# A change to a kernel

A Trainium2 kernel in raw Bass. Each change is traced through the code before it is run; then its result is given, and at the end why.

## The inputs

From the reference program:

~~~python
D_MODEL = 1024
BATCH = 1
SEQ = 128
DEPTH = 2
DEC_BATCH = 1
DEC_SEQ = 1024
PAST_LEN = 128
GRID_W = 64
EPS = 1e-6
D_A = 512
SHORT_K = 3
EMB_DIM = 33
FILT_ORDER = 64
DECAY_TARGET = 1e-2
FAST_DECAY_PCT = 0.3
SLOW_DECAY_PCT = 1.5
MIN_DECAY = math.log(DECAY_TARGET) / SLOW_DECAY_PCT
MAX_DECAY = math.log(DECAY_TARGET) / FAST_DECAY_PCT
N_HEADS_B = 8
Q_RANK = 256
KV_RANK = 256
NOPE_DIM = 64
ROPE_DIM = 32
V_DIM = 64
ROPE_BASE = 10000.0
D_B = N_HEADS_B * V_DIM
QK_DIM = NOPE_DIM + ROPE_DIM
ATTN_SCALE = 1.0 / math.sqrt(QK_DIM)
Q_BLOCK = 128
D_C = 1024
N_GROUPS_C = 8
G_C = D_C // N_GROUPS_C
N_EVEN = (DEPTH + 1) // 2
N_ODD = DEPTH // 2
IN_E = 4 * D_A + Q_RANK + KV_RANK + ROPE_DIM + D_B
SPLIT_E = [3 * D_A, 4 * D_A, 4 * D_A + Q_RANK, 4 * D_A + Q_RANK + KV_RANK, 4 * D_A + Q_RANK + KV_RANK + ROPE_DIM]
kernel_name = 'hybrid_hyena_mla_fnet_prefix_step'
~~~

The reference program's inputs, by name, type and shape:

~~~text
x_prompt: float32 [1, 128, 1024]
x_sample: float32 [1, 1024, 1024]
c: float32 [1, 1024]
cache_ckv: float32 [1, 1, 128, 256]
cache_krope: float32 [1, 1, 128, 32]
c_ctx: float32 [1024]
norm_g: float32 [2, 1024]
w_mod: float32 [2, 1024, 3072]
b_mod: float32 [2, 3072]
w_in_e: float32 [1, 1024, 3104]
conv_w: float32 [1, 3, 1536]
conv_b: float32 [1, 1536]
filt_w1: float32 [1, 33, 64]
filt_b1: float32 [1, 64]
filt_w2: float32 [1, 64, 64]
filt_b2: float32 [1, 64]
filt_w3: float32 [1, 64, 1024]
hyena_skip: float32 [1, 512]
q_norm_g: float32 [1, 256]
kv_norm_g: float32 [1, 256]
w_uq: float32 [1, 256, 768]
w_ukv: float32 [1, 256, 1024]
w_out_e: float32 [1, 1024, 1024]
w_in_o: float32 [1, 1024, 2048]
fnet_w: float32 [1, 8, 128, 128]
w_out_o: float32 [1, 1024, 1024]
final_g: float32 [1024]
~~~

## The kernel

This version passes the check below. Parts that the changes do not touch are left out, as marked.

~~~python
import math
from contextlib import ExitStack
import numpy as np
import concourse.bass as bass
from concourse import mybir
F32 = mybir.dt.float32
F32R = mybir.dt.float32r
ALU = mybir.AluOpType
ACT = mybir.ActivationFunctionType
P = 128
D = 1024
KT = D // P
LS, LP = 1024, 128
TOK = LS + LP
NT = TOK // P
PROMPT = NT - 1
CHUNKS = [(0, 512), (512, 512), (1024, 128)]
T3 = TOK // 3
EPS = 1e-6
DA = 512
CA = DA // P
BANDS = 16
EMB = 2 * BANDS + 1
FO = 64
HEADS, NOPE, ROPE, VD, RANK = 8, 64, 32, 64, 256
# ... lines 26 to 32 left out
HALF = LS // 2
NK = HALF // P
GROUPS = 8
FQ = HALF // 2 + 2
LAT = 2 * RANK + ROPE
R_BMOD, R_NG, R_CW, R_CB, R_SKIP, R_ALL = 0, 48, 64, 100, 112, 116
MAGIC = 1.5 * 2.0 ** 23
TWO_PI_HI = 6.28125
TWO_PI_LO = float(np.float32(2 * math.pi - 6.28125))
PI_IN = 3.1415925
def build(nc, T):
    ctx = ExitStack()
    with ctx:
        place = [0]
        def sb(name, width, also_rounded=False):
# ... lines 48 to 51 left out
        def sem(name):
            return ctx.enter_context(nc.semaphore(name))
        def sems(name, n):
            return [sem(f"{name}{i}") for i in range(n)]
        def split(ap, a):
            return ap.rearrange("p (a b) -> p a b", a=a)
        H, H_r = sb("H", 18432, True)
        H2 = 9216
        SCR, SCR_r = sb("SCR", 9600, True)
        WR, WR_r = sb("WR", 5120, True)
        KV, KV_r = sb("KV", 12544, True)
        WX, WX_r = sb("WX", 1024, True)
        KR_, VR = KV[:, 0:7424], KV[:, 7424:12544]
        bank = ctx.enter_context(nc.psum_tensor("bank", [P, 8, 512], F32))
        def banks(b, n, lo, hi):
            return bank[:, b:b + n, :].rearrange("p a n -> p (a n)")[:, lo:hi]
        ident = sb("ident", P)
        ones = sb("ones", P)
        half_neg = sb("half_neg", 2)
        vec_rows, cond_rows = WX[:, 0:P], WX[:, P:2 * P]
        col = sb("col", R_ALL)
# ... lines 73 to 75 left out
        LATS = sb("LATS", 2048)
        lat_g = LATS[:, 0:512]
        lat = [LATS[:, 512 * i:512 * (i + 1)] for i in (1, 2)]
        rope_t = split(LATS[:, 1536:2048], 2)
        rope_q = sb("rope_q", LS)
        kro = split(sb("kro", 10 * ROPE)[:, :], 10)
        krs = split(sb("krs", 8 * ROPE)[:, :], 8)
        krr = split(sb("krr", 10 * ROPE)[:, :], 10)
        fw1 = sb("fw1", FO)
        fw2 = sb("fw2", FO)
        fb = sb("fb", 2)
        fw3 = sb("fw3", 2 * DA)
        tp = split(sb("tp", 2 * P)[:, :], 2)
        tpi = split(sb("tpi", 2 * P)[:, :], 2)
# ... lines 90 to 93 left out
        rnorm = sb("rnorm", 2 * CA)
        amax = sb("amax", 2)
        nmax = sb("nmax", 2)
# ... lines 97 to 105 stand in the diff
        zz = H[:, H2:H2 + NK * 4 * DA].rearrange("p (k q n) -> p k q n", k=NK, q=4)
        yT = split(H[:, 0:KT * TOK], KT)
        y1T = split(SCR[:, 0:KT * TOK], KT)
# ... lines 109 to 116 left out
        vt = SCR[:, TOK:2 * TOK]
        x0 = SCR[:, 2 * TOK:3 * TOK]
        ga = SCR[:, 3 * TOK:4 * TOK]
# ... lines 120 to 135 stand in the diff
        sgate = SCR[:, TOK * 6:TOK * 7]
        vpair = split(SCR[:, TOK * 7:TOK * 7 + 10 * P], 10)
        w_raw = [split(SCR[:, 5 * TOK + 1024 * i:5 * TOK + 1024 * (i + 1)], KT) for i in range(3)]
        w_lo = [split(SCR_r[:, 5 * TOK + 1024 * i:5 * TOK + 1024 * (i + 1)], KT) for i in range(3)]
        w_hi = [split(m, KT) for m in (WX_r[:, :], WR_r[:, 0:1024], WR_r[:, 1024:2048])]
# ... lines 141 to 150 stand in the diff
        rtmp = WR[:, 1792:2176]
        fw = WR[:, 4096:4224]
# ... lines 153 to 173 left out
        yt = KR_[:, 5676:6828]
        cg = KR_[:, 6828:7084]
# ... lines 176 to 182 stand in the diff
        x_sq, x_rs, x_n = sem("x_sq"), sem("x_rs"), sem("x_n")
# ... lines 184 to 203 stand in the diff
        v_pair, pads_made = sem("v_pair"), sem("pads_made")
        s_mm, s_max, s_exp, p_norm = sem("s_mm"), sem("s_max"), sem("s_exp"), sem("p_norm")
# ... lines 206 to 213 left out
        csw_mm, csw_cp, u_mm, u_cp, gt_mm, gt_cp = (sem(n) for n in ("csw_mm", "csw_cp", "u_mm", "u_cp", "gt_mm", "gt_cp"))
        ab_mm, ab_e, ab_o = sem("ab_mm"), sem("ab_e"), sem("ab_o")
        y_mm, cd_cp, y_rel, y_done = sem("y_mm"), sem("cd_cp"), sem("y_rel"), sem("y_done")
# ... lines 217 to 236 left out
                    self.eng.wait_ge(self.s, self.i * self.per + self.n + self.k)
        @block.sync
# ... lines 239 to 244 stand in the diff
                src = T["x_prompt"] if t == PROMPT else T["x_sample"][t * P:(t + 1) * P, :]
                sp.dma_start(xs[:, t, :], src).then_inc(x_in[t], 16)
            sp.dma_start(w_lat_raw, T["w_lat"]).then_inc(wlat_in, 16)
            sp.dma_start(ckc, T["cache_ckv"]).then_inc(ckc_in, 16)
            with sp.Fori(1, 3) as i:
                for s in range(4):
                    src = T["w_mod"][bass.ds(i * 4 + s, 1)].rearrange("a p k n -> p a k n")
# ... lines 252 to 257 left out
            for d, s in smalls:
                sp.dma_start(d, s).then_inc(small_in, 16)
# ... lines 260 to 274 stand in the diff
                sp.dma_start(w_raw[j % 3].unsqueeze(1), src).then_inc(wr_in[j], 16)
            with sp.Fori(0, CA - 1) as i:
                for j, ahead, used in ((3, 0, 0), (4, 0, 1), (2, 1, 2), (0, 1, 3), (1, 1, 4)):
# ... lines 278 to 304 stand in the diff
                sp.dma_start(w_q[s], T["w_q"][s]).then_inc(wq_in[s], 16)
                sp.dma_start(w_k[s], T["w_k"][s]).then_inc(wq_in[s], 16)
            sp.dma_start(sgate, T["sp_g"][0]).then_inc(sg_in, 16)
# ... lines 308 to 317 left out
            for t in range(NT):
                src = T["x_prompt"] if t == PROMPT else T["x_sample"][t * P:(t + 1) * P, :]
# ... lines 320 to 330 left out
            with sp.Fori(1, GROUPS) as i:
                for j in range(2):
                    sp.wait_ge((u_mm, gt_mm)[j], i)
                    sp.dma_start(o_raw[j].unsqueeze(1), T["w_io"][j, bass.ds(i, 1)].rearrange("a p k n -> p a k n")).then_inc(ow_in[j], 16)
                    if j == 0:
                        sp.wait_ge(csw_mm, i)
                        sp.dma_start(fw.unsqueeze(1), T["fnet_w"][bass.ds(i, 1)].rearrange("a p n -> p a n")).then_inc(fw_in, 16)
# ... lines 338 to 344 stand in the diff
            for t in range(NT):
                sp.wait_ge(out_ready, t + 1)
# ... lines 347 to 354 stand in the diff
                for n, (l, r) in enumerate(pairs):
                    last = nc.tensor.matmul(out, l, r, start=(n == 0), stop=(n == len(pairs) - 1))
                return last
            def product3(out, pairs):
                return product(out, [(l[a], r[b]) for l, r in pairs for a, b in ((0, 0), (0, 1), (1, 0))])
            pe.wait_ge(consts_made, 3)
# ... lines 361 to 366 stand in the diff
                for s in range(4):
                    pe.wait_ge(wm_in[s], i * 16 + 16)
                    pe.wait_ge(mr_cp, i * 4 + (s + 1))
# ... lines 370 to 376 stand in the diff
                for ch, (_, width) in enumerate(CHUNKS):
                    tiles = range(4 * ch, 4 * ch + width // P)
# ... lines 379 to 418 left out
            with pe.Fori(0, CA) as c:
                for j in range(5):
# ... lines 421 to 429 left out
                    if j == 2:
                        pe.wait_ge(v_ready, c + 1)
                        for odd in range(2):
# ... lines 433 to 435 left out
                            last.then_inc((v_T6, v_T7)[odd], 1)
                        pe.wait_ge(v_rel6, c * 2 + 2)
# ... lines 438 to 467 stand in the diff
                if kt:
                    pe.wait_ge(k_cp, kt)
                for q in range(4):
                    last = product(bank[:, q, :], [(tf[s][:, q, n, :], sd[:, n + NK * (q // 2), q % 2, :]) for n in range(NK)])
# ... lines 472 to 477 stand in the diff
            pe.wait_ge(k_cp, NK)
            for q in range(2):
                nc.tensor.matmul(bank[:, q, :], tp[:, q, :], sd[:, PROMPT, q, :], start=True, stop=True)
# ... lines 481 to 496 stand in the diff
                if t >= 2:
                    pe.wait_ge(v_all_cp, t - 1)
                product(bank[:, 6 + t % 2, :], [(keysT[:, k, t * P:(t + 1) * P], w_v[:, k, :]) for k in range(2)]).then_inc(v_all_mm, 1)
# ... lines 500 to 509 left out
            with pe.Fori(0, HEADS // 2) as i:
                for s in range(2):
                    def project(s, steps):
                        for n in steps:
# ... lines 514 to 521 left out
                            wt, src, m = (w_q[s], cqT, P) if n < 3 else (w_k[s], keysT, NOPE)
# ... lines 523 to 525 left out
                    def scores(t):
# ... lines 527 to 529 left out
                        b0 = 3 * (t % 2)
# ... lines 531 to 602 left out
            pe.wait_ge(h_lo, 48)
# ... lines 604 to 609 stand in the diff
                                                                [m[:, k, T3 * n:T3 * (n + 1)] for m in hT]) for k in range(KT)])
# ... lines 611 to 627 left out
                for n in range(5):
                    if n >= 2:
                        pe.wait_ge(*((ab_e, g * 3 + n // 2) if n % 2 == 0 else (ab_o, g * 2 + 1)))
                    for m_ in range(2 if n < 4 else 1):
                        t = 2 * n + m_
                        if t < PROMPT:
                            odd, q = divmod(t, NK)
# ... lines 635 to 643 left out
                product(bank[:, 7, 0:P], [(ab[:, PROMPT, q * P:(q + 1) * P], tlp[:, q, :]) for q in range(2)]).then_inc(y_mm, 1)
            pe.wait_ge(y_rel, GROUPS + 1)
            out_product(1)
        @block.scalar
# ... lines 648 to 653 stand in the diff
                nc.scalar.activation(junk[l][t % 2], src[:, t, :], ACT.Square, accum_out=ssq[:, NT * l + t:NT * l + t + 1]).then_inc(x_sq, 1)
            def layer_input(l):
                for e in range(24):
                    ch, k = divmod(e, KT)
                    a, w = CHUNKS[ch]
                    grp = ch // 2
# ... lines 660 to 666 stand in the diff
                        act.wait_ge(h_full, 24 * l + e + 1)
                        nc.scalar.copy(hT[0][:, k, a:a + w], tmp).then_inc(h_hi, 1)
# ... lines 669 to 702 left out
            for t in range(NT + 1):
# ... lines 704 to 711 left out
                if t:
                    act.wait_ge(l_T, t + 1)
                    src = bank[:, 4 + (t - 1) % 2, :].rearrange("p (a k n) -> p a k n", a=2, k=2)
# ... lines 715 to 725 left out
            def hyena_input(c, last):
                for j, (dst, m0) in enumerate(((u1, 4), (vt, 8), (x0, 0))):
# ... lines 728 to 733 left out
                    act.wait_ge(d_mm, c * 5 + (j + 1))
                    if j == 1:
                        act.wait_ge(sp_v, c * 16 + 16)
# ... lines 737 to 743 stand in the diff
                act.wait_ge(v_T6, c * 2 + 2)
                nc.scalar.copy(vtm[:, PROMPT, bass.ds(c * P, P)], bank[:, 6, 0:P]).then_inc(v_rel6, 1)
# ... lines 746 to 753 left out
                nc.scalar.activation(split(gb, 3), bank[:, 0:3, 0:T3], ACT.Silu).then_inc(d_rel[4], 1)
                spill(c, xg_ready, 1, x0, "sp_x", sp_x)
                spill(c, d_rel[4], 2, gb, "sp_g", sp_g)
# ... lines 757 to 778 stand in the diff
            act.wait_ge(k_mm, NK + 1)
            act.wait_ge(z_made, NK)
# ... lines 781 to 785 left out
            with act.Fori(0, HEADS // 2) as i:
# ... lines 787 to 792 left out
                for s in range(2):
                    def exps(t):
                        act.wait_ge(s_max, i * 18 + (9 * s + t + 1))
                        b0 = 3 * (t % 2)
                        src, dst = (bank[:, b0:b0 + 3, 0:KS3], split(px[t % 2], 3)) if t < PROMPT else (bank[:, b0, 0:P], px[t % 2][:, 0:P])
# ... lines 798 to 819 left out
            def o_split_hi(j, g):
                act.wait_ge(ow_in[j], g * 16 + 16)
                nc.scalar.copy(o_hi[j], o_raw[j]).then_inc((uw_his, gw_his)[j], 1)
            o_split_hi(1, 0)
            o_split_hi(0, 0)
            def fourier(g, last):
                act.wait_ge(csw_mm, g + 1)
# ... lines 827 to 833 stand in the diff
                    nc.scalar.copy(ab[:, 2 * n:2 * n + 2, :], split(bank[:, 7, :], 2)).then_inc(ab_o, 1)
                if not last:
                    o_split_hi(1, g + 1)
# ... lines 837 to 848 stand in the diff
            link = Chain(dve, dve_done)
            tscal, stt, tt_ = nc.vector.tensor_scalar, nc.vector.scalar_tensor_tensor, nc.vector.tensor_tensor
            dve.wait_ge(vec_T, 1)
            dve.wait_ge(cond_made, 1)
            link(nc.vector.tensor_copy(col[:, :], bank[:, 7, 0:R_ALL]))
            def modulation():
                dve.wait_ge(mod_T, 1)
                nc.vector.tensor_tensor(modc, split(bank[:, 0, 0:96], 48), col[:, R_BMOD:R_BMOD + 48].unsqueeze(2).broadcast_to([P, 48, 2]),
                                        ALU.add).then_inc(mod_made, 1)
                dve.wait_ge(mod_made, 1)
                for l in range(2):
# ... lines 860 to 865 stand in the diff
                    tscal(dst[:, t, :], src[:, t, :], rstd[:, NT * l + t:NT * l + t + 1], None, ALU.mult).then_inc(x_n, 1)
            def layer_input(l):
# ... lines 868 to 874 stand in the diff
                    else:
                        dve.wait_ge(h_hi, 12 * l + e // 2 + 1)
                    tt_(hT[1][:, k, a:a + w], tmp, hT[0][:, k, a:a + w].bitcast(F32), ALU.subtract).then_inc(h_lo, 1)
# ... lines 878 to 908 left out
            def tap(dst, b, w, right):
                d, ps, r = split(dst, 3), bank[:, b:b + 3, 0:T3], int(right)
                add = lambda o, i: stt(o, i, w, o, ALU.mult, ALU.add)
# ... lines 912 to 919 left out
            def hyena_input(c, final):
# ... lines 921 to 927 stand in the diff
                        dve.wait_ge(d_rel[1], c + 1)
                        tt_(vt, vt, u1, ALU.mult).then_inc(v_ready, 1)
# ... lines 930 to 935 left out
            with dve.Fori(0, CA - 1) as c:
# ... lines 937 to 973 stand in the diff
                link(tt_(vp[:, 2:4, :], vs[:, 0:2, :], vs[:, 2:4, :], ALU.subtract))
                dve.wait_ge(kp_made, kt + 1)
# ... lines 976 to 986 left out
            tt_(yp[:, 0, :], kp[:, 0, :], kp[:, 1, :], ALU.subtract)
            tt_(yp[:, 1, :], kp[:, 2, :], kp[:, 3, :], ALU.add).then_inc(z_made, 1)
# ... lines 989 to 1001 stand in the diff
                    grp, h = divmod(n, 2)
                    if n:
                        dve.wait_ge(dg_mm, 4 * l + n)
                    for a in range(4):
                        last = tscal(diag[:, a, :], ident[:, :], modc[:, 24 * l + 16 + 4 * h + a, grp:grp + 1], None, ALU.mult)
                    last.then_inc(dg_made, 1)
# ... lines 1008 to 1014 stand in the diff
                nc.vector.tensor_copy(vpair, vall[:, :, bass.ds(i * P, P)]).then_inc(v_pair, 1)
# ... lines 1016 to 1029 left out
                for s in range(2):
                    def maxima(t):
                        dve.wait_ge(s_mm, i * 18 + (9 * s + t + 1))
                        b0, m = 3 * (t % 2), t % 2
                        src = bank[:, b0:b0 + 3, 0:KS3] if t < PROMPT else bank[:, b0, 0:P]
# ... lines 1035 to 1098 left out
            def o_split_lo(j, g):
                dve.wait_ge((uw_his, gw_his)[j], g + 1)
                tt_(o_lo[j], o_raw[j], o_hi[j].bitcast(F32), ALU.subtract).then_inc((uw_los, gw_los)[j], 1)
            o_split_lo(1, 0)
# ... lines 1103 to 1128 stand in the diff
            link.end(GROUPS)
            out_los(1)
# ... lines 1131 to 1135 left out
        def _(pool):
            link = Chain(pool, pool_done)
# ... lines 1138 to 1146 left out
            def row_norms(l):
                for t in range(NT):
                    a = NT * l + t
                    pool.wait_ge(x_sq, a + 1)
                    inverse_root(rstd[:, a:a + 1], ssq[:, a:a + 1], D, 1).then_inc(x_rs, 1)
            row_norms(0)
            for t in range(NT):
# ... lines 1154 to 1162 stand in the diff
                nc.gpsimd.tensor_tensor(kp[:, 0:2, :], ks[:, 0:2, :], ks[:, 2:4, :], ALU.add)
                nc.gpsimd.tensor_tensor(kp[:, 2:4, :], ks[:, 0:2, :], ks[:, 2:4, :], ALU.subtract).then_inc(kp_made, 1)
            pool.wait_ge(i_done, CA)
# ... lines 1166 to 1170 left out
def tables():
# ... lines 1172 to 1181 left out
    zs, ds = positions(LS)
# ... lines 1183 to 1247 left out
def kernel(**inputs):
# ... lines 1249 to 1252 left out
    T = {n: nc.dram_tensor(f"{n}_in", a.shape, F32, kind="ExternalInput").ap() for n, a in arrays.items()}
    for n, shape in OUTS.items():
        T[n] = nc.dram_tensor(f"{n}_out", shape, F32, kind="ExternalOutput").ap()
    for n in SPILLS:
        T[n] = nc.dram_tensor(f"{n}_rows", (CA, P, TOK), F32, kind="Internal").ap()
    T["sp_1"] = nc.dram_tensor("sp_1_rows", (NT, P, D), F32, kind="Internal").ap()
# ... lines 1259 to 1262 left out
~~~

## The check

Each version is built for the chip and then run in the instruction-level simulator with its race detector on. The run must end, and the outputs must be finite and agree with the reference within bounds. A version can fail by a data race, a semaphore race, a deadlock, NaN or inf, wrong values, a read of memory that it has not written, or a refusal by the build. The simulator fills memory that was never written with NaN and refuses most reads of bytes that still belong to an earlier tile. The race detector takes semaphore waits and drains, with what follows from them, as order. Queue order serves between TensorE's matmuls and transposes, except in the row-tile case below; on another engine it does not order a compute instruction's write after an earlier compute instruction's read, whatever the distance. It also counts as data races, when nothing orders them, two engines on one PSUM bank and 32-partition quadrant, reads included; two matmuls from different row tiles of one tiling mode into one bank and quadrant; and two Pool instructions in which different Q7 cores both read or both write the same 16 partitions, the cores being counted from each operand's start partition. A wait on an engine's compute instruction covers its earlier compute instructions. Most reads of SBUF or PSUM bytes last written under another tensor's name are refused, padding included.

## Change 1, to the kernel above

~~~diff
--- before.py
+++ after.py
@@ -97,9 +97,9 @@
         rsum = sb("rsum", 2)
         rinv = sb("rinv", 2)
         wm = [split(H[:, 4096 * i:4096 * (i + 1)], KT) for i in range(4)]
-        mod_rows = KR_[0:2, 0:6 * D]
+        mod_rows = KR_[64:66, 0:6 * D]
         hT = [split(H_r[:, a:a + KT * TOK], KT) for a in (0, H2)]
-        h_tmp = [KR_[:, 4132 + 512 * i:4644 + 512 * i] for i in range(4)]
+        h_tmp = [[KR_[:, a + 512 * i:a + 512 * (i + 1)] for i in range(4)] for a in (0, 4132)]
         w_lat_raw = split(VR[:, 0:KT * LAT], KT)
         w_lat = [split(WR_r[:, 768:5120], KT), split(KV_r[:, 7424:7424 + KT * LAT], KT)]
         sd = H[:, 0:NT * 2 * DA].rearrange("p (t s n) -> p t s n", t=NT, s=2)
@@ -120,16 +120,16 @@
         gb = SCR[:, 4 * TOK:5 * TOK]
         f_z = KR_[:, 4864:4864 + TOK]
         f_x = KR_[:, 6144:6144 + TOK]
-        f_r = SCR[:, 7 * TOK:8 * TOK]
+        f_r = KR_[:, 0:TOK]
         f_h = [split(SCR[:, 1024 * i:1024 * (i + 1)], 2) for i in range(2)]
-        f_abs = split(SCR[:, 2048:3072], 2)
-        f_mag = [split(SCR[:, 3072 + 1024 * i:4096 + 1024 * i], 2) for i in range(2)]
+        f_mag = [split(SCR[:, 2048 + 1024 * i:3072 + 1024 * i], 2) for i in range(2)]
+        norm_rows = WX[0:1, 0:2 * DA]
         ks = split(SCR[:, 0:2048], 4)
         vs = split(SCR[:, 2048:4096], 4)
         kp = split(SCR[:, 4096:6144], 4)
         vp = split(SCR[:, 6144:8192], 4)
-        yp = split(SCR[:, 8192:9216], 2)
-        ti = SCR[:, 0:8192].rearrange("p (k q n) -> p k q n", k=NK, q=4)
+        yp = split(WX[:, 0:1024], 2)
+        ti = [split(m, 4) for m in (WR[:, 0:2048], WR[:, 2048:4096], SCR[:, 0:2048], SCR[:, 2048:4096])]
         qT = [SCR[:, TOK * i:TOK * (i + 1)] for i in range(2)]
         px = [SCR[:, TOK * (2 + i):TOK * (3 + i)] for i in range(2)]
         pT = [split(SCR[:, TOK * (4 + i):TOK * (5 + i)], NT) for i in range(2)]
@@ -141,10 +141,10 @@
         o_raw = [split(WR[:, 1024 * i:1024 * (i + 1)], KT) for i in range(2)]
         o_lo = [split(WR_r[:, 1024 * i:1024 * (i + 1)], KT) for i in range(2)]
         o_hi = [split(WR_r[:, 1024 * i:1024 * (i + 1)], KT) for i in (2, 3)]
-        decay = split(WR[:, 0:NT * DA], NT)
+        decay = [WR[:, 2048 + DA * t:2048 + DA * (t + 1)] for t in range(6)] + [VR[:, 4608:5120], SCR[:, 8832:8832 + DA], WX[:, 0:DA]]
         tf = [WR[:, 2048 * i:2048 * (i + 1)].rearrange("p (q n k) -> p q n k", q=4, n=NK) for i in range(2)]
-        vf_in = [WR[:, TOK * i:TOK * (i + 1)] for i in range(2)]
-        xg_in = [WR[:, TOK * (2 + i):TOK * (3 + i)] for i in range(2)]
+        vf_in = [SCR[:, 4096 + TOK * i:4096 + TOK * (i + 1)] for i in range(2)]
+        xg_in = [SCR[:, 4096 + TOK * (2 + i):4096 + TOK * (3 + i)] for i in range(2)]
         w_v = split(WR[:, 0:1024], 2)
         w_q = [split(WR[:, 1024 + 256 * i:1280 + 256 * i], 2) for i in range(2)]
         w_k = [split(WR[:, 1536 + 128 * i:1664 + 128 * i], 2) for i in range(2)]
@@ -176,7 +176,7 @@
         tlp = split(KR_[:, 7084:7340], 2)
         consts_made = sem("consts_made")
         vec_in, small_in, wlat_in, ckc_in = sem("vec_in"), sem("small_in"), sem("wlat_in"), sem("ckc_in")
-        vec_T, cols_made, cond_made = sem("vec_T"), sem("cols_made"), sem("cond_made")
+        vec_T, cond_made = sem("vec_T"), sem("cond_made")
         wm_in, wm_used, mod_made = sems("wm_in", 4), sem("wm_used"), sem("mod_made")
         mr_cp, mod_T = sem("mr_cp"), sem("mod_T")
         x_in = sems("x_in", NT)
@@ -184,20 +184,20 @@
         x_T, h_full, h_hi, h_lo = sem("x_T"), sem("h_full"), sem("h_hi"), sem("h_lo")
         wl_hi, wl_lo = sem("wl_hi"), sem("wl_lo")
         l_mm, l_sq, l_rs, l_lat, l_T, l_cp = (sem(n) for n in ("l_mm", "l_sq", "l_rs", "l_lat", "l_T", "l_cp"))
-        kr_in, kr_rot, kr_T, kr_cp = sem("kr_in"), sem("kr_rot"), sem("kr_T"), sem("kr_cp")
-        st_ckv, st_kro = sem("st_ckv"), sem("st_kro")
-        wr_in, d_mm, d_mid, d_rel = sems("wr_in", 5), sem("d_mm"), sems("d_mid", 3), sems("d_rel", 5)
+        kr_rot, kr_T, kr_cp = sem("kr_rot"), sem("kr_T"), sem("kr_cp")
+        st_state = sem("st_state")
+        wr_in, d_mm, d_mid, d_rel = sems("wr_in", 5), sem("d_mm"), sem("d_mid"), sems("d_rel", 5)
         v_ready, v_T6, v_T7, v_rel6, v_rel7 = (sem(n) for n in ("v_ready", "v_T6", "v_T7", "v_rel6", "v_rel7"))
         xg_ready = sem("xg_ready")
         w_his, w_los = sem("w_his"), sem("w_los")
         sp_v, sp_x, sp_g = sem("sp_v"), sem("sp_x"), sem("sp_g")
         f_in, f_mm, f_red, f_sin = sem("f_in"), sem("f_mm"), sem("f_red"), sem("f_sin")
-        dec_in, fh_mm, fh_made, fh_abs, sd_made = (sem(n) for n in ("dec_in", "fh_mm", "fh_made", "fh_abs", "sd_made"))
-        nrm_mm, nrm_made = sem("nrm_mm"), sem("nrm_made")
+        dec_in, fh_mm, fh_made, fh_zero, sd_made = (sem(n) for n in ("dec_in", "fh_mm", "fh_made", "fh_zero", "sd_made"))
+        nrm_mm, nrm_made, nrm_cp, nrm_T, sd_diff, z_in = (sem(n) for n in ("nrm_mm", "nrm_made", "nrm_cp", "nrm_T", "sd_diff", "z_in"))
         tf_in = sems("tf_in", 2)
         k_mm, k_cp, v_mm, v_cp, kp_made, z_made = (sem(n) for n in ("k_mm", "k_cp", "v_mm", "v_cp", "kp_made", "z_made"))
         fh_mag = sem("fh_mag")
-        ti_in, vf_in_s, xg_in_s, i_mm, i_done = sem("ti_in"), sems("vfr", 2), sems("xgr", 2), sem("i_mm"), sem("i_done")
+        ti_in, vx_in, i_mm, i_done = sems("ti_in", 2), sems("vx_in", 2), sem("i_mm"), sem("i_done")
         wv_in, wq_in, v_all_mm, v_all_cp = sem("wv_in"), sems("wq_in", 2), sem("v_all_mm"), sem("v_all_cp")
         dg_made, dg_mm, gb_cp = sem("dg_made"), sem("dg_mm"), sem("gb_cp")
         pj_mm, pj_q, pj_k = sem("pj_mm"), sem("pj_q"), sem("pj_k")
@@ -239,6 +239,8 @@
         def _(sp):
             sp.dma_start(vec_rows[0:R_ALL, :], T["vecs"]).then_inc(vec_in, 16)
             sp.dma_start(cond_rows[0:16, :], T["cond"]).then_inc(vec_in, 16)
+            for d, src in ((fw1[0:EMB, :], T["f_w1"]), (fw2[0:FO, :], T["f_w2"]), (fb[0:FO, :], T["f_b"]), (f_z[0:EMB, :], T["zT"])):
+                sp.dma_start(d, src).then_inc(z_in, 16)
             for i in range(4):
                 sp.dma_start(wm[i], T["w_mod"][i]).then_inc(wm_in[i], 16)
             for t in range(NT):
@@ -260,15 +262,12 @@
             sp.wait_ge(x_T, 24)
             for j in range(3):
                 sp.dma_start(w_raw[j], T["w_in"][j, 0]).then_inc(wr_in[j], 16)
-            fsm = [(fw1[0:EMB, :], T["f_w1"]), (fw2[0:FO, :], T["f_w2"]), (fb[0:FO, :], T["f_b"]),
-                   (fw3[0:FO, :], T["f_w3"]), (tp, T["tp"]), (tpi, T["tpi"])]
+            fsm = [(fw3[0:FO, :], T["f_w3"]), (tp, T["tp"]), (tpi, T["tpi"])]
             for d, s in fsm:
                 sp.dma_start(d, s).then_inc(f_in, 16)
-            sp.wait_ge(h_lo, 24)
-            sp.dma_start(f_z[0:EMB, :], T["zT"]).then_inc(f_in, 16)
             sp.wait_ge(l_lat, NT)
-            sp.dma_start(T["state_ckv"], lat[PROMPT % 2][:, RANK:]).then_inc(st_ckv, 16)
-            sp.dma_start(T["state_krope"], kro[:, 9, :]).then_inc(st_kro, 16)
+            sp.dma_start(T["state_ckv"], lat[PROMPT % 2][:, RANK:]).then_inc(st_state, 16)
+            sp.dma_start(T["state_krope"], kro[:, 9, :]).then_inc(st_state, 16)
             def w_load(j, ahead, used, c):
                 src = T["w_in"][j, ahead:CA][bass.ds(c, 1)].rearrange("a p k n -> p a k n")
                 sp.wait_ge(d_mm, c * 5 + (used + 1))
@@ -278,27 +277,33 @@
                     w_load(j, ahead, used, i)
             for j, ahead, used in ((3, 0, 0), (4, 0, 1)):
                 w_load(j, ahead, used, CA - 1)
+            sp.wait_ge(l_lat, NT)
+            for a, b in ((0, 6), (6, 7), (7, 8)):
+                sp.dma_start(decay[a] if b == a + 1 else WR[:, 2048:5120], T["decay"][:, a:b, :].rearrange("p t n -> p (t n)")).then_inc(dec_in, 16)
+            sp.wait_ge(d_mm, 5 * CA - 1)
+            sp.dma_start(decay[PROMPT], T["decay"][:, PROMPT, :]).then_inc(dec_in, 16)
             sp.wait_ge(d_mm, 5 * CA)
-            sp.dma_start(decay, T["decay"]).then_inc(dec_in, 16)
-            sp.wait_ge(fh_abs, NT)
-            for s in range(2):
-                sp.dma_start(tf[s], T["tf"][s]).then_inc(tf_in[s], 16)
+            sp.dma_start(tf[0], T["tf"][0]).then_inc(tf_in[0], 16)
+            sp.wait_ge(fh_made, 4)
+            sp.dma_start(tf[1], T["tf"][1]).then_inc(tf_in[1], 16)
             for s in range(2):
                 sp.wait_ge(v_mm, s + 1)
                 sp.dma_start(tf[s], T["tf"][2 + s]).then_inc(tf_in[s], 16)
-            sp.wait_ge(v_mm, NK)
-            sp.wait_ge(sp_v, 16 * (CA + 1))
-            sp.wait_ge(sp_x, 16 * (CA + 1))
-            sp.wait_ge(sp_g, 16 * (CA + 1))
+            for s in range(2):
+                sp.wait_ge(v_mm, NK - 1 + s)
+                sp.dma_start(ti[s], T["ti"][:, s]).then_inc(ti_in[0], 16)
+            sp.wait_ge(z_made, NK + 1)
+            for s in (2, 3):
+                sp.dma_start(ti[s], T["ti"][:, s]).then_inc(ti_in[1], 16)
+            for m in (sp_v, sp_x, sp_g):
+                sp.wait_ge(m, 16 * (CA + 1))
             for c in range(2):
-                sp.dma_start(vf_in[c], T["sp_v"][c]).then_inc(vf_in_s[c], 16)
-                sp.dma_start(xg_in[c], T["sp_x"][c]).then_inc(xg_in_s[c], 16)
-            sp.wait_ge(z_made, NK + 1)
-            sp.dma_start(ti, T["ti"]).then_inc(ti_in, 16)
+                sp.dma_start(vf_in[c], T["sp_v"][c]).then_inc(vx_in[c], 16)
+                sp.dma_start(xg_in[c], T["sp_x"][c]).then_inc(vx_in[c], 16)
             for c in range(2, CA):
                 sp.wait_ge(i_done, c - 1)
-                sp.dma_start(vf_in[c % 2], T["sp_v"][c]).then_inc(vf_in_s[c % 2], 16)
-                sp.dma_start(xg_in[c % 2], T["sp_x"][c]).then_inc(xg_in_s[c % 2], 16)
+                sp.dma_start(vf_in[c % 2], T["sp_v"][c]).then_inc(vx_in[c % 2], 16)
+                sp.dma_start(xg_in[c % 2], T["sp_x"][c]).then_inc(vx_in[c % 2], 16)
             sp.wait_ge(i_done, CA)
             sp.dma_start(w_v, T["w_v"]).then_inc(wv_in, 16)
             for s in range(2):
@@ -338,7 +343,7 @@
             sp.wait_ge(gt_mm, GROUPS)
             for h in range(2):
                 sp.dma_start(wo_raw[1][:, :, 512 * h:512 * (h + 1)], T["w_oo"][:, :, 512 * h:512 * (h + 1)]).then_inc(wo_in[h], 16)
-            sp.wait_ge(y_done, GROUPS)
+            sp.wait_ge(y_done, GROUPS + 1)
             for t in range(NT):
                 sp.dma_start(xo[:, t, :], T["sp_1"][t]).then_inc(x_in[t], 16)
             sp.dma_start(fgb, T["final_g"].partition_broadcast(P)).then_inc(fg_in, 16)
@@ -347,8 +352,7 @@
                 dst = T["y_prompt"] if t == PROMPT else T["y_sample"][t * P:(t + 1) * P, :]
                 sp.dma_start(dst, xo[:, t, :]).then_inc(st_out, 16)
             sp.wait_ge(st_out, 16 * NT)
-            sp.wait_ge(st_ckv, 16)
-            sp.wait_ge(st_kro, 16)
+            sp.wait_ge(st_state, 32)
         @block.tensor
         def _(pe):
             def product(out, pairs):
@@ -361,6 +365,13 @@
             pe.wait_ge(vec_in, 32)
             nc.tensor.transpose(bank[:, 7, 0:R_ALL], vec_rows[0:R_ALL, :], ident[0:R_ALL, 0:R_ALL])
             nc.tensor.transpose(bank[:, 7, P:P + 16], cond_rows[0:16, :], ident[0:16, 0:16]).then_inc(vec_T, 1)
+            pe.wait_ge(z_in, 64)
+            for layer, (w, rows) in enumerate(((fw1, EMB), (fw2, FO))):
+                if layer:
+                    pe.wait_ge(f_sin, 1)
+                for n, (a, width) in enumerate(CHUNKS):
+                    last = nc.tensor.matmul(bank[0:FO, 4 + n, 0:width], w[0:rows, :], f_z[0:rows, a:a + width], start=True, stop=True)
+                last.then_inc(f_mm, 1)
             pe.wait_ge(cond_made, 1)
             pe.sem_inc(mr_cp, 4)
             with pe.Fori(0, 3) as i:
@@ -370,7 +381,7 @@
                     product(bank[0:2, s, :], [(cond[:, k, :], wm[s][:, k, :]) for k in range(KT)]).then_inc(wm_used, 1)
             pe.wait_ge(mr_cp, 16)
             for n in range(48):
-                last = nc.tensor.transpose(bank[:, 0, 2 * n:2 * n + 2], mod_rows[:, n * P:(n + 1) * P], ident[0:2, 0:2])
+                last = nc.tensor.transpose(bank[:, 0, 2 * n:2 * n + 2], mod_rows[:, n * P:(n + 1) * P], ident[64:66, 64:66])
             last.then_inc(mod_T, 1)
             def layer_input_T(l, src):
                 e = 0
@@ -438,30 +449,28 @@
                         nc.tensor.transpose(bank[:, 6, 0:P], vt[:, LS:TOK], ident[:, :]).then_inc(v_T6, 1)
             pe.wait_ge(d_rel[4], CA + 1)
             pe.wait_ge(d_rel[3], CA + 1)
-            pe.wait_ge(f_in, 16 * 7)
-            for n, (a, w) in enumerate(CHUNKS):
-                last = nc.tensor.matmul(bank[0:FO, n, 0:w], fw1[0:EMB, :], f_z[0:EMB, a:a + w], start=True, stop=True)
-            last.then_inc(f_mm, 1)
-            pe.wait_ge(f_sin, 1)
-            for n, (a, w) in enumerate(CHUNKS):
-                last = nc.tensor.matmul(bank[0:FO, n, 0:w], fw2[0:FO, :], f_z[0:FO, a:a + w], start=True, stop=True)
-            last.then_inc(f_mm, 1)
+            pe.wait_ge(f_in, 48)
             pe.wait_ge(f_sin, 2)
+            pe.wait_ge(v_rel6, 2 * CA + 1)
+            pe.wait_ge(v_rel7, CA + 1)
+            def magnitude_sums(t):
+                pe.wait_ge(fh_mag, t + 1)
+                for j in range(2):
+                    last = nc.tensor.matmul(bank[0:1, 6 + t // PROMPT, :], ones[:, 0:1], f_mag[t % 2][:, j, :],
+                                            start=(t in (0, PROMPT) and j == 0), stop=(t >= PROMPT - 1 and j == 1))
+                last.then_inc(nrm_mm, 1)
             for t in range(NT):
                 if t >= 3:
                     pe.wait_ge(fh_made, t - 2)
                 for j in range(2):
                     last = nc.tensor.matmul(bank[:, 2 * (t % 3) + j, :], f_z[0:FO, t * P:(t + 1) * P], fw3[0:FO, j * DA:(j + 1) * DA], start=True, stop=True)
                 last.then_inc(fh_mm, 1)
-            pe.wait_ge(fh_abs, NT)
-            pe.wait_ge(v_rel6, 2 * CA + 1)
-            for w in range(2):
-                for c in range(CA):
-                    last = nc.tensor.matmul(bank[:, 6, w * CA + c:w * CA + c + 1], f_abs[:, w, c * P:(c + 1) * P], ones[:, 0:1], start=True, stop=True)
-            last.then_inc(nrm_mm, 1)
+                if t:
+                    magnitude_sums(t - 1)
+            magnitude_sums(PROMPT)
+            pe.wait_ge(fh_made, NT)
             pe.wait_ge(sd_made, NT)
-            pe.wait_ge(nrm_made, 1)
-            pe.wait_ge(v_rel7, CA + 1)
+            pe.wait_ge(sd_diff, NT)
             for kt in range(NK):
                 s = kt % 2
                 pe.wait_ge(tf_in[s], 16 * (kt // 2 + 1))
@@ -472,6 +481,12 @@
                 last.then_inc(k_mm, 1)
                 if kt:
                     pe.wait_ge(v_cp, kt)
+                else:
+                    pe.wait_ge(nrm_cp, 1)
+                    for n in range(2 * CA):
+                        last = nc.tensor.transpose(bank[:, 7, n:n + 1], norm_rows[:, n * P:(n + 1) * P], ident[0:1, 0:1])
+                    last.then_inc(nrm_T, 1)
+                    pe.wait_ge(nrm_made, 1)
                 for q in range(4):
                     last = product(bank[:, 4 + q, :], [(tf[s][:, q, n, :], vtm[:, n + NK * (q // 2), :]) for n in range(NK)])
                 last.then_inc(v_mm, 1)
@@ -481,16 +496,28 @@
             for q in range(2):
                 last = nc.tensor.matmul(bank[:, 2 + q, :], tp[:, q, :], vtm[:, PROMPT, :], start=True, stop=True)
             last.then_inc(k_mm, 1)
+            def inverse(c, kts):
+                b0 = (4, 0)[c % 2]
+                for odd in range(2):
+                    for kt in kts:
+                        for q in range(2):
+                            nc.tensor.matmul(bank[:, b0 + odd, :], zz[:, kt, 2 * odd + q, c * P:(c + 1) * P], ti[kt][:, 2 * odd + q, :],
+                                             start=(kt == 0 and q == 0), stop=(kt == NK - 1 and q == 1))
+                if kts[-1] == NK - 1:
+                    product(bank[:, b0 + 2, 0:P], [(yp[:, q, c * P:(c + 1) * P], tpi[:, q, :]) for q in range(2)]).then_inc(i_mm, 1)
+            pe.wait_ge(v_cp, NK)
+            pe.wait_ge(z_made, NK - 1)
+            pe.wait_ge(ti_in[0], 32)
+            inverse(0, (0, 1))
+            pe.wait_ge(k_cp, NK + 1)
+            inverse(1, (0, 1))
             pe.wait_ge(z_made, NK + 1)
-            pe.wait_ge(ti_in, 16)
-            for c in range(CA):
-                if c >= 2:
-                    pe.wait_ge(i_done, c - 1)
-                b0 = 3 * (c % 2)
-                for odd in range(2):
-                    product(bank[:, b0 + odd, :], [(zz[:, kt, 2 * odd + q, c * P:(c + 1) * P], ti[:, kt, 2 * odd + q, :])
-                                                   for kt in range(NK) for q in range(2)])
-                product(bank[:, b0 + 2, 0:P], [(yp[:, q, c * P:(c + 1) * P], tpi[:, q, :]) for q in range(2)]).then_inc(i_mm, 1)
+            pe.wait_ge(ti_in[1], 32)
+            inverse(0, (2, 3))
+            inverse(1, (2, 3))
+            for c in range(2, CA):
+                pe.wait_ge(i_done, c - 1)
+                inverse(c, range(NK))
             pe.wait_ge(i_done, CA)
             pe.wait_ge(wv_in, 16)
             for t in range(10):
@@ -604,6 +631,7 @@
             pe.wait_ge(tl_in, 48)
             pe.sem_inc(gt_cp, 1)
             pe.sem_inc(y_rel, 1)
+            pe.sem_inc(y_done, 1)
             with pe.Fori(0, GROUPS) as g:
                 def third(j, n):
                     return product3(bank[:, 3 * j + n, 0:T3], [([m[j][:, k, :] for m in (o_hi, o_lo)],
@@ -648,6 +676,9 @@
         def _(act):
             act.wait_ge(vec_T, 1)
             nc.scalar.activation(cond.rearrange("p k g -> p g k"), split(bank[:, 7, P:P + 16], 2), ACT.Silu).then_inc(cond_made, 1)
+            for n in range(2):
+                act.wait_ge(f_red, n + 1)
+                nc.scalar.activation(f_z[0:FO, :], f_x[0:FO, :], ACT.Sin).then_inc(f_sin, 1)
             def square(l, t, src):
                 if t >= 2:
                     act.wait_ge(x_sq, NT * l + t - 1)
@@ -660,7 +691,7 @@
                     act.wait_ge(x_T, 24 * l + e + 1)
                     if e >= 4:
                         act.wait_ge(h_lo, 24 * l + e - 3)
-                    tmp = h_tmp[e % 4][:, 0:w]
+                    tmp = h_tmp[l][e % 4][:, 0:w]
                     nc.scalar.activation(tmp, bank[:, 1 + e % 6, 0:w], ACT.Identity, scale=gsc[:, 8 * l + k, grp:grp + 1],
                                          bias=modc[:, 24 * l + k, grp:grp + 1]).then_inc(h_full, 1)
                     if e % 2 == 0:
@@ -737,7 +768,7 @@
                     if j == 2:
                         act.wait_ge(sp_x, c * 16 + 16)
                     nc.scalar.activation(split(dst, 3), bank[:, 3 * (j % 2):3 * (j % 2) + 3, 0:T3], ACT.Identity, scale=col[:, bass.ds(c + (R_CW + 12 + m0), 1)],
-                                         bias=col[:, bass.ds(c + (R_CB + m0), 1)]).then_inc(d_mid[j], 1)
+                                         bias=col[:, bass.ds(c + (R_CB + m0), 1)]).then_inc(d_mid, 1)
                 for odd in range(2):
                     act.wait_ge((v_T6, v_T7)[odd], c * (2 - odd) + 1)
                     nc.scalar.copy(vtm[:, NK * odd:NK * (odd + 1), bass.ds(c * P, P)], split(bank[:, 6 + odd, :], NK)).then_inc((v_rel6, v_rel7)[odd], 1)
@@ -757,22 +788,21 @@
             with act.Fori(0, CA - 1) as c:
                 hyena_input(c, False)
             hyena_input(CA - 1, True)
-            for n in range(2):
-                act.wait_ge(f_red, n + 1)
-                nc.scalar.activation(f_z[0:FO, :], f_x[0:FO, :], ACT.Sin).then_inc(f_sin, 1)
-            act.wait_ge(sp_x, 16 * (CA + 1))
-            act.wait_ge(sp_g, 16 * (CA + 1))
             for t in range(NT):
                 act.wait_ge(fh_made, t + 1)
                 if t >= 2:
-                    act.wait_ge(fh_abs, t - 1)
+                    act.wait_ge(nrm_mm, t - 1)
                 nc.scalar.activation(f_mag[t % 2], f_h[t % 2], ACT.Abs).then_inc(fh_mag, 1)
+            act.wait_ge(nrm_mm, NT)
+            act.wait_ge(fh_made, NT)
+            nc.scalar.copy(split(norm_rows, 2), bank[0:1, 6:8, :]).then_inc(nrm_cp, 1)
             for kt in range(NK):
                 act.wait_ge(k_mm, kt + 1)
                 if kt:
                     act.wait_ge(z_made, kt)
                 else:
                     act.wait_ge(sd_made, NT)
+                    act.wait_ge(sd_diff, NT)
                 nc.scalar.copy(ks, bank[:, 0:4, :]).then_inc(k_cp, 1)
                 act.wait_ge(v_mm, kt + 1)
                 nc.scalar.copy(vs, bank[:, 4:8, :]).then_inc(v_cp, 1)
@@ -827,7 +857,10 @@
                 nc.scalar.copy(csw[:, :], bank[:, 7, 0:256]).then_inc(csw_cp, 1)
                 act.wait_ge(u_mm, g + 1)
                 nc.scalar.copy(split(uT, 3), bank[:, 0:3, 0:T3]).then_inc(u_cp, 1)
+                if not last:
+                    o_split_hi(0, g + 1)
                 act.wait_ge(gt_mm, g + 1)
+                act.wait_ge(y_done, g + 1)
                 nc.scalar.activation(split(sg, 3), bank[:, 3:6, 0:T3], ACT.Silu).then_inc(gt_cp, 1)
                 for n in (1, 3):
                     act.wait_ge(ab_mm, g * 5 + (n + 1))
@@ -837,12 +870,10 @@
                 act.wait_ge(y_mm, g + 1)
                 nc.scalar.copy(cd[:, 0, :], bank[:, 2, 0:FQ])
                 nc.scalar.copy(cd[:, 1, :], bank[:, 6, 0:FQ]).then_inc(cd_cp, 1)
-                if not last:
-                    o_split_hi(0, g + 1)
             with act.Fori(0, GROUPS - 1) as g:
                 fourier(g, False)
             fourier(GROUPS - 1, True)
-            act.wait_ge(y_done, GROUPS)
+            act.wait_ge(y_done, GROUPS + 1)
             out_his(1, residual_square(1, xo))
         @block.vector
         def _(dve):
@@ -860,6 +891,15 @@
                     last = stt(gsc[:, 8 * l:8 * l + 8, :], modc[:, 24 * l + 8:24 * l + 16, :], 1.0,
                                col[:, R_NG + 8 * l:R_NG + 8 * l + 8].unsqueeze(2).broadcast_to([P, KT, 2]), ALU.add, ALU.mult)
                 last.then_inc(mod_made, 1)
+            dve.wait_ge(z_in, 64)
+            for n in range(2):
+                dve.wait_ge(f_mm, n + 1)
+                link(tscal(f_x[0:FO, :], banks(4, 3, 0, TOK)[0:FO], fb[0:FO, n:n + 1], None, ALU.add))
+                link(tscal(f_r[0:FO, :], f_x[0:FO, :], 1.0 / (2 * math.pi), MAGIC, ALU.mult, ALU.add))
+                link(tscal(f_r[0:FO, :], f_r[0:FO, :], MAGIC, None, ALU.subtract))
+                link(stt(f_x[0:FO, :], f_r[0:FO, :], -TWO_PI_HI, f_x[0:FO, :], ALU.mult, ALU.add))
+                link(stt(f_x[0:FO, :], f_r[0:FO, :], -TWO_PI_LO, f_x[0:FO, :], ALU.mult, ALU.add))
+                tscal(f_x[0:FO, :], f_x[0:FO, :], PI_IN, -PI_IN, ALU.min, ALU.max).then_inc(f_red, 1)
             def normalise(l, dst, src):
                 for t in range(NT):
                     dve.wait_ge(x_rs, NT * l + t + 1)
@@ -868,7 +908,7 @@
                 for e in range(24):
                     ch, k = divmod(e, KT)
                     a, w = CHUNKS[ch]
-                    tmp = h_tmp[e % 4][:, 0:w]
+                    tmp = h_tmp[l][e % 4][:, 0:w]
                     if e % 2:
                         dve.wait_ge(h_full, 24 * l + e + 1)
                         link(nc.vector.tensor_copy(hT[0][:, k, a:a + w], tmp))
@@ -921,7 +961,7 @@
                 link.loop(c, 3)
                 for j, (dst, m0) in enumerate(((u1, 4), (vt, 8), (x0, 0))):
                     w_split_lo(j + 1, c)
-                    dve.wait_ge(d_mid[j], c + 1)
+                    dve.wait_ge(d_mid, c * 3 + (j + 1))
                     link(tap(dst, 3 * (j % 2), col[:, bass.ds(c + (R_CW + m0), 1)], False))
                     tap(dst, 3 * (j % 2), col[:, bass.ds(c + (R_CW + 24 + m0), 1)], True).then_inc(d_rel[j], 1)
                     if j == 1:
@@ -937,37 +977,25 @@
                 hyena_input(c, False)
             hyena_input(CA - 1, True)
             link.end(CA)
-            for n in range(2):
-                dve.wait_ge(f_mm, n + 1)
-                link(tscal(f_x[0:FO, :], bank[0:FO, 0:3, :].rearrange("p a n -> p (a n)")[:, 0:TOK], fb[0:FO, n:n + 1], None, ALU.add))
-                link(tscal(f_r[0:FO, :], f_x[0:FO, :], 1.0 / (2 * math.pi), MAGIC, ALU.mult, ALU.add))
-                link(tscal(f_r[0:FO, :], f_r[0:FO, :], MAGIC, None, ALU.subtract))
-                link(stt(f_x[0:FO, :], f_r[0:FO, :], -TWO_PI_HI, f_x[0:FO, :], ALU.mult, ALU.add))
-                link(stt(f_x[0:FO, :], f_r[0:FO, :], -TWO_PI_LO, f_x[0:FO, :], ALU.mult, ALU.add))
-                tscal(f_x[0:FO, :], f_x[0:FO, :], PI_IN, -PI_IN, ALU.min, ALU.max).then_inc(f_red, 1)
             dve.wait_ge(sp_v, 16 * (CA + 1))
             dve.wait_ge(sp_x, 16 * (CA + 1))
-            link(nc.vector.memset(f_abs, 0.0))
-            dve.wait_ge(dec_in, 16)
-            for t in range(NT):
-                w = int(t == PROMPT)
+            dve.wait_ge(dec_in, 64)
+            for t in range(NT):
                 dve.wait_ge(fh_mm, t + 1)
                 if t >= 2:
                     dve.wait_ge(sd_made, t - 1)
-                b = 2 * (t % 3)
-                tt_(f_h[t % 2][:, 0, :], bank[:, b, :], decay[:, t, :], ALU.mult)
-                link_made = tt_(f_h[t % 2][:, 1, :], bank[:, b + 1, :], decay[:, t, :], ALU.mult)
-                link_made.then_inc(fh_made, 1)
-                dve.wait_ge(fh_mag, t + 1)
-                link(tt_(f_abs[:, w, :], f_mag[t % 2][:, 0, :], f_abs[:, w, :], ALU.add))
-                last = tt_(f_abs[:, w, :], f_mag[t % 2][:, 1, :], f_abs[:, w, :], ALU.add)
+                    dve.wait_ge(fh_mag, t - 1)
+                    dve.wait_ge(sd_diff, t - 1)
+                b, f = 2 * (t % 3), f_h[t % 2]
+                tt_(f, bank[:, b:b + 2, :], decay[t].unsqueeze(1).broadcast_to([P, 2, DA]), ALU.mult).then_inc(fh_made, 1)
+                dve.wait_ge(fh_made, t + 1)
                 if t in (0, PROMPT):
-                    link(last)
-                    last = nc.vector.memset(f_h[t % 2][0:1, 1, :], 0.0)
-                last.then_inc(fh_abs, 1)
-                dve.wait_ge(fh_abs, t + 1)
-            dve.wait_ge(nrm_mm, 1)
-            nc.vector.reciprocal(rnorm[:, :], bank[:, 6, 0:2 * CA]).then_inc(nrm_made, 1)
+                    dve.wait_ge(fh_mag, t + 1)
+                    nc.vector.memset(f[0:1, 1, :], 0.0).then_inc(fh_zero, 1)
+                    dve.wait_ge(fh_zero, 1 + t // PROMPT)
+                tt_(sd[:, t, 1, :], f[:, 0, :], f[:, 1, :], ALU.subtract).then_inc(sd_diff, 1)
+            dve.wait_ge(nrm_T, 1)
+            nc.vector.reciprocal(rnorm[:, :], bank[:, 7, 0:2 * CA]).then_inc(nrm_made, 1)
             for kt in range(NK):
                 dve.wait_ge(v_cp, kt + 1)
                 tt_(vp[:, 0:2, :], vs[:, 0:2, :], vs[:, 2:4, :], ALU.add)
@@ -989,13 +1017,12 @@
             for c in range(CA):
                 s = c % 2
                 vf = vf_in[s]
-                dve.wait_ge(vf_in_s[s], 16 * (c // 2 + 1))
-                dve.wait_ge(xg_in_s[s], 16 * (c // 2 + 1))
+                dve.wait_ge(vx_in[s], 32 * (c // 2 + 1))
                 link(tscal(vf, vf, col[:, R_SKIP + c:R_SKIP + c + 1], None, ALU.mult))
                 dve.wait_ge(i_mm, c + 1)
                 for odd in range(2):
-                    stt(vf[:, odd:LS:2], bank[:, 3 * s + odd, :], rnorm[:, c:c + 1], vf[:, odd:LS:2], ALU.mult, ALU.add)
-                link(stt(vf[:, LS:TOK], bank[:, 3 * s + 2, 0:P], rnorm[:, CA + c:CA + c + 1], vf[:, LS:TOK], ALU.mult, ALU.add))
+                    stt(vf[:, odd:LS:2], bank[:, 4 - 4 * s + odd, :], rnorm[:, c:c + 1], vf[:, odd:LS:2], ALU.mult, ALU.add)
+                link(stt(vf[:, LS:TOK], bank[:, 4 - 4 * s + 2, 0:P], rnorm[:, CA + c:CA + c + 1], vf[:, LS:TOK], ALU.mult, ALU.add))
                 tt_(yT[:, c, :], vf, xg_in[s], ALU.mult).then_inc(i_done, 1)
             def gate_rows(l):
                 for n in range(4):
@@ -1008,7 +1035,7 @@
                     dve.wait_ge(dg_mm, 4 * l + n + 1)
                     nc.vector.tensor_copy(gateb[:, grp, h * 512:(h + 1) * 512], bank[:, 6, :]).then_inc(gb_cp, 1)
             dve.wait_ge(i_done, CA)
-            dve.wait_ge(st_ckv, 16)
+            dve.wait_ge(st_state, 32)
             gate_rows(0)
             with dve.Fori(0, HEADS // 2) as i:
                 link.loop(i, 2 * (3 + 2 * NT))
@@ -1103,26 +1130,26 @@
             o_split_lo(0, 0)
             def fourier(g, final):
                 link.loop(g, 2)
+                if not final:
+                    o_split_lo(0, g + 1)
                 for n in (0, 2, 4):
                     dve.wait_ge(ab_mm, g * 5 + (n + 1))
                     w = 2 if n < 4 else 1
                     nc.vector.tensor_copy(ab[:, 2 * n:2 * n + w, :], split(bank[:, 6, 0:256 * w], w)).then_inc(ab_e, 1)
+                if not final:
+                    o_split_lo(1, g + 1)
                 dve.wait_ge(cd_cp, g + 1)
                 for q in range(2):
                     tt_(tt[:, 2 * q, :], bank[:, q, 0:FQ], cd[:, q, :], ALU.add)
                     last = tt_(tt[:, 2 * q + 1, :], bank[:, q, 0:FQ], cd[:, q, :], ALU.subtract)
                 link(last)
                 tt_(y1T[:, bass.ds(g, 1), LS:TOK].rearrange("p a n -> p (a n)"), bank[:, 7, 0:P], sg[:, LS:TOK], ALU.mult).then_inc(y_rel, 1)
-                if not final:
-                    o_split_lo(1, g + 1)
                 n = HALF // 2
                 tt_(yt[:, 0:n + 1], tt[:, 0, 0:n + 1], tt[:, 2, 0:n + 1], ALU.add)
                 tt_(yt[:, 2 * n:n:-1], tt[:, 1, 0:n], tt[:, 3, 0:n], ALU.subtract)
                 tt_(yt[:, 2 * n + 1:3 * n + 1], tt[:, 1, 1:n + 1], tt[:, 3, 1:n + 1], ALU.add)
                 link(tt_(yt[:, 4 * n - 1:3 * n:-1], tt[:, 0, 1:n], tt[:, 2, 1:n], ALU.subtract))
                 tt_(y1T[:, bass.ds(g, 1), 0:LS].rearrange("p a n -> p (a n)"), yt[:, 0:LS], sg[:, 0:LS], ALU.mult).then_inc(y_done, 1)
-                if not final:
-                    o_split_lo(0, g + 1)
             with dve.Fori(0, GROUPS - 1) as g:
                 fourier(g, False)
             fourier(GROUPS - 1, True)
@@ -1154,9 +1181,10 @@
                 pool.wait_ge(l_sq, t + 1)
                 inverse_root(rstd2[:, 2 * t:2 * t + 2], ssq2[:, 2 * t:2 * t + 2], RANK, 2).then_inc(l_rs, 1)
             for t in range(NT):
-                pool.wait_ge(fh_abs, t + 1)
-                nc.gpsimd.tensor_tensor(sd[:, t, 0, :], f_h[t % 2][:, 0, :], f_h[t % 2][:, 1, :], ALU.add)
-                nc.gpsimd.tensor_tensor(sd[:, t, 1, :], f_h[t % 2][:, 0, :], f_h[t % 2][:, 1, :], ALU.subtract).then_inc(sd_made, 1)
+                pool.wait_ge(fh_made, t + 1)
+                if t in (0, PROMPT):
+                    pool.wait_ge(fh_zero, 1 + t // PROMPT)
+                nc.gpsimd.tensor_tensor(sd[:, t, 0, :], f_h[t % 2][:, 0, :], f_h[t % 2][:, 1, :], ALU.add).then_inc(sd_made, 1)
             pool.wait_ge(sp_g, 16 * (CA + 1))
             for kt in range(NK):
                 pool.wait_ge(k_cp, kt + 1)
~~~

### Trace

1. The diff in order:
   - `mod_rows` moves to partitions 64:66. `h_tmp` gets a per-layer base (0 or 4132). `f_r` goes to KR_ 0:1152, `f_mag` to SCR 2048:4096, and `norm_rows` and `yp` to WX.
   - `ti` becomes two WR and two SCR tiles. `decay` is scattered. `vf_in`/`xg_in` move to SCR 4096:8704.
   - Semaphores `z_in`, `st_state`, `fh_zero`, `sd_diff`, `nrm_cp`, `nrm_T` and `vx_in` appear; `d_mid` becomes single.
   - SP loads filter inputs first, decay in four DMAs, and tf/ti earlier.
   - The PE filter layers run first, on banks 4-6. Magnitude sums use banks 6/7, and `inverse` uses banks 4-6 and 0-2.
   - ACT and DVE follow. Pool keeps only the sum half of `sd`.
   - The Fourier splits move, and `y_done` gains a PE increment.

2. Early filter. Four DMAs give `z_in` 64, awaited by PE and DVE. Layer 0 writes banks 4, 5 and 6 (512, 512, 128) and sets `f_mm` 1. DVE reads them through `banks(4, 3, 0, TOK)`, and `f_red` 1 releases the Sin. Is `f_z` overwritten while PE reads it? ACT's write follows `f_red` 1, hence `f_mm` 1. PE's second layer waits `f_sin` 1, after DVE has read the banks. The second `f_x` write follows `f_mm` 2, hence `f_sin` 1, so ACT's read is done. No cycle exists: DVE, ACT and PE alternate.

3. Does the early `f_z` (KR_ 4864:6016, partitions 0:64) survive? `mod_rows` spans columns 0:6144 but only partitions 64:66. Layer 0's `h_tmp` is 0:2048, and layer 1's 4132:6180 comes long after `fh_mm`. `f_r` (0:1152) is read last before `f_red` 2, which ACT awaits before any `h_tmp` write. Other users of KR_ stand in omitted lines. The old `mod_rows` columns and the old `f_z` residence bear on 0:6144, while the early lifetime of 6144:7296 is not fully printed.

4. Transposing `mod_rows` uses `ident[64:66, 64:66]`, so both operands start at partition 64 and the block is the 2x2 identity. The output stays in bank 0, behind `mr_cp` 16.

5. Decay space. The WR tiles 2048:5120 hold six 512 columns, and `w_hi` stays in WR below 2048 or in WX. `w_lat[0]` ends with `l_lat` NT. Tile 6 is KV 12032:12544, and `w_lat[1]` ends at 7424+4352=11776. Tile 7 is SCR 8832:9344, and `w_raw[2]` ends at 5760+3072=8832. Tile 8 is WX 0:512. Weights with j%3=0 use WX, the last is j=3 of c=3, and `d_mm` 19 is exactly its completion. Four DMAs give 64, which DVE awaits.

6. Is a tf load early? `tf[0]` (WR 0:2048) waits `d_mm` 20. `tf[1]` (2048:4096) covers decay 0..3 and waits `fh_made` 4, so t=0..3 have been multiplied. Tiles 4 and 5 sit above 4096. Closed.

7. The filter loop at t=0: DVE sets `fh_made` 1, ACT takes the magnitude, and `fh_mag` 1 lets DVE clear row 0. `fh_zero` 1 then releases both the DVE difference and the Pool sum. At t=4, PE waited `fh_made` 2 and reuses banks 2,3. DVE waits `sd_made`, `fh_mag` and `sd_diff` at 3, so all readers of `f_h[0]` from t=2 are done. At t=8, `fh_zero` 2 is 1+8//8. ACT's `f_mag` rewrite at t waits `nrm_mm` t-1, the PE read of t-2. The sources x0 and vt under `f_h`/`f_mag` are covered by DVE's `sp_v`/`sp_x` waits before `fh_made` 1, which ACT awaits. gb starts at 4608, beyond `f_mag`.

8. Magnitude accumulation: bank 6 starts at t=0,j=0 and ends at t=7; bank 7 holds only t=8. Each bank has one open group, after `v_rel6` 9 and `v_rel7` 5. PE issues `fh_mm(t)` before waiting `fh_mag` t, so there is no cycle. ACT's `norm_rows` copy waits `nrm_mm` 9 and `fh_made` 9, so `decay[8]` in WX has been read. Eight transposes place column w*4+c in bank 7, matching `rnorm`. PE waits `nrm_made` before writing 4-7, which closes the bank 7 reader.

9. Main transform. Banks 0-3 wait `fh_made` 9. `ks`/`vs` overwrite `f_h`/`f_mag` after `sd_made`, `sd_diff` and `nrm_mm`. `yp` overwrites `norm_rows` after `nrm_T`.

10. Inverse. `ti[0]` waits `v_mm` 3, the last tf[0] read (kt=2); `ti[1]` waits 4. `ti[2]`, `ti[3]` and `vf_in`/`xg_in` overlay ks, vs, kp and vp only after `z_made` 5, the final `yp` increment. Does PE collide with a copy? c=0 takes banks 4,5 after `v_cp` 4, and c=1 takes 0,1 after `k_cp` 5. Start occurs only at kt=0,q=0 and the groups lie in separate banks, so the Trainium skill's `first_mm` clearing reaches no other open sum. DVE reads 4-4s: 4, 0, 4, 0, agreeing. c=2 waits `i_done` 1 and c=3 waits 2. `vx_in` reaches 32 then 64, and the second pair is issued after `i_done`, so partial counts cannot mix.

11. `d_mid` is incremented by ACT in order, 3 per c; waits c*3+j+1 give 1,2,3 and finally 12. `st_state` 32 needs both stores.

12. Fourier. ACT's `o_split_hi(0, g+1)` follows `u_mm` g+1 and the new `ow_in`, so PE no longer reads `o_hi[0]`. DVE at the top of g waits `uw_his` g+2, which depends on `u_mm` g+1 using low parts made in trip g-1; trip 0 uses the pre-loop split. Is an implied order lost? `uw_los` no longer implies that DVE has finished reading `sg`. The new `act.wait_ge(y_done, g + 1)` supplies it: 1 from PE at g=0, PE plus one DVE at g=1, and 8 at g=7; final waits are 9.

13. The same loss for `yt`, `tt` and banks 0/1: the `yt` writes of the next trip follow `link(last)`, a later DVE wait that covers the previous `y_done` instruction. `tt` reads precede the linked last `yt` write. Bank reads end at `y_rel`; its PE loop wait is not printed, though its preset and final GROUPS+1 fit one per trip. The PE and DVE increments of `y_done` are ordered, since DVE's first depends on ACT passing `y_done` 1.

14. Weighing: no printed fault was found. The riskiest access is ACT's `sg` write in the next trip, closed by `act.wait_ge(y_done, g + 1)`; next are the early residents of KR_, partly hidden. The forecast is that the check is passed.

Verdict before the run: it passes the check (chance of passing: 80 in 100).

### Result

The version passed the check.

## Why change 1 passed

A near version failed with a data race:

~~~text
RaceCondition: Single-core race (core 0)
WRITE(KV_55) without proper synchronization with prior op READ(KV_55) which is DVE instruction #966, but this WRITE is only synchronized with DVE instructions through #961.
Prior Instruction I-6029 : DVE TensorTensor out=[dt.float32@SCR_51_set:R[DVE_tmp_6032][[9600, 128], [1, 1024]]] in=[dt.float32@KV_55_set+5676:[[12544, 128], [1, 1024]], dt.float32@KV_55_set+8576:[[12544, 128], [1, 1024]]] op=AluOpType.mult  update:S[y_done]++1
[cut]
~~~

From that version to this one:

~~~diff
--- before.py
+++ after.py
@@ -344,5 +344,5 @@
             for h in range(2):
                 sp.dma_start(wo_raw[1][:, :, 512 * h:512 * (h + 1)], T["w_oo"][:, :, 512 * h:512 * (h + 1)]).then_inc(wo_in[h], 16)
-            sp.wait_ge(y_done, GROUPS)
+            sp.wait_ge(y_done, GROUPS + 1)
             for t in range(NT):
                 sp.dma_start(xo[:, t, :], T["sp_1"][t]).then_inc(x_in[t], 16)
@@ -632,4 +632,5 @@
             pe.sem_inc(gt_cp, 1)
             pe.sem_inc(y_rel, 1)
+            pe.sem_inc(y_done, 1)
             with pe.Fori(0, GROUPS) as g:
                 def third(j, n):
@@ -860,4 +861,5 @@
                     o_split_hi(0, g + 1)
                 act.wait_ge(gt_mm, g + 1)
+                act.wait_ge(y_done, g + 1)
                 nc.scalar.activation(split(sg, 3), bank[:, 3:6, 0:T3], ACT.Silu).then_inc(gt_cp, 1)
                 for n in (1, 3):
@@ -872,5 +874,5 @@
                 fourier(g, False)
             fourier(GROUPS - 1, True)
-            act.wait_ge(y_done, GROUPS)
+            act.wait_ge(y_done, GROUPS + 1)
             out_his(1, residual_square(1, xo))
         @block.vector
~~~

The easiest place to break is `sg`, which ACT rewrites each trip while DVE's last multiply of the previous trip may still read it. Before the change, `o_split_lo(0, g + 1)` stood after that multiply. The next trip's PE product needed those low parts, so its completion, awaited by ACT, most likely implied the read was over (PE's waits on `uw_los` are left out). The change moves this split ahead of the multiply (`o_split_lo(1, g + 1)` already stood before it), and that implied order goes.

The near version shows the loss. Its prior op is the DVE multiply with `update:S[y_done]++1`, reading KV at 5676 (`yt`) and 8576. It is #966, and the write is ordered only through #961. Counting back over the four `yt` operations, #961 is the multiply that increments `y_rel`. The writer is cut from the message; likely it is ACT's `Silu` into `sg`.

The passing version adds `act.wait_ge(y_done, g + 1)` before that write. PE's `pe.sem_inc(y_done, 1)` lets trip 0 through. At g=1 the value 2 needs DVE's first increment, and at g=7 the value 8 needs seven. The end waits become `GROUPS + 1`, 9.

The deciding rule is the check's: one engine's compute write must be ordered after another engine's earlier compute read of the same bytes by semaphore waits or drains, with what follows from them.

On a chip. No chip run of this version is shown, and a pass in the simulator leaves that open.

The trace in hindsight. The forecast was right. Step 12 decided it: it asked whether `uw_los` no longer implied that DVE had finished with `sg`, and closed that with the new wait, counting 1, 2, 8 and 9 correctly. Step 7 lists only x0 and vt under the new tiles; `ga` (SCR 3456:4608) also overlaps `f_mag` (2048:4096), and its readers are left out. Steps 3 and 13 rested partly on left-out lines: the early users of KR_ 6144:7296 and PE's wait on `y_rel`. The pass settles both for the simulator, and the `ga` overlap too.

To carry over. When an operation that feeds another engine is moved ahead of a buffer's last read, check whether its semaphore was what ordered the next trip's overwrite. If a direct wait replaces it, recount its preset, first, second and last trips and every end wait on that semaphore.
